# A change to a kernel

A Trainium2 kernel in raw Bass. Each change is traced through the code before it is run; then its result is given, and at the end why.

## The inputs

From the reference program:

~~~python
D_MODEL = 1024
BATCH = 1
SEQ = 512
DEPTH = 1
DEC_BATCH = 8
DEC_SEQ = 1
PAST_LEN = 4096
PAGE_SIZE = 128
D_MIX = D_MODEL
D_POOL = D_MIX // 4
D_CONV = D_MIX // 4
D_LRU = D_MIX // 2
D_IN = D_POOL + 2 * D_CONV + 2 * D_LRU
SPLITS = (D_POOL, D_POOL + D_CONV, D_POOL + 2 * D_CONV, D_POOL + 2 * D_CONV + D_LRU)
POOL_WINDOWS = (2, 4, 8, 16)
N_POOL_GROUPS = len(POOL_WINDOWS)
POOL_GROUP = D_POOL // N_POOL_GROUPS
POOL_BUF = max(POOL_WINDOWS) - 1
CONV_WIDTH = 31
CONV_BUF = CONV_WIDTH - 1
LRU_CONV_WIDTH = 4
LRU_BUF = LRU_CONV_WIDTH - 1
LRU_HEADS = 8
LRU_HEAD_DIM = D_LRU // LRU_HEADS
LRU_C = 8.0
N_EXPERTS = 32
TOP_K = 4
D_FF = D_MODEL
SWIGLU_ALPHA = 1.702
SWIGLU_LIMIT = 7.0
MOE_BLOCK = 128
RMS_EPS = 1e-6
LN_EPS = 1e-5
kernel_name = "hybrid_pool_conformer_rglru_moe_decoder_step"
~~~

The reference program's inputs, by name, type and shape:

~~~text
x_prompt: float32 [1, 512, 1024]
x_sample: float32 [8, 1, 1024]
state_pool: float32 [1, 8, 15, 256]
state_conv: float32 [1, 8, 30, 256]
state_lru_conv: float32 [1, 8, 3, 512]
state_lru_h: float32 [1, 8, 512]
c_prompt: float32 [1, 1024]
c_sample: float32 [8, 1024]
ada_w: float32 [1, 1024, 6144]
ada_b: float32 [1, 6144]
norm1_g: float32 [1, 1024]
w_in: float32 [1, 1024, 1792]
pool_w: float32 [1, 4, 64, 64]
pool_scale: float32 [1, 256]
conv_dw: float32 [1, 31, 256]
conv_b: float32 [1, 256]
conv_ln_g: float32 [1, 256]
conv_ln_b: float32 [1, 256]
lru_conv_w: float32 [1, 4, 512]
lru_conv_b: float32 [1, 512]
lru_wa: float32 [1, 8, 64, 64]
lru_ba: float32 [1, 512]
lru_wx: float32 [1, 8, 64, 64]
lru_bx: float32 [1, 512]
lru_lambda: float32 [1, 512]
w_out: float32 [1, 1024, 1024]
norm2_g: float32 [1, 1024]
router_w: float32 [1, 1024, 32]
router_b: float32 [1, 32]
moe_w_gate: float32 [1, 32, 1024, 1024]
moe_b_gate: float32 [1, 32, 1024]
moe_w_up: float32 [1, 32, 1024, 1024]
moe_b_up: float32 [1, 32, 1024]
moe_w_down: float32 [1, 32, 1024, 1024]
moe_b_down: float32 [1, 32, 1024]
final_g: float32 [1024]
~~~

## The kernel

This version passes the check below. Parts that the changes do not touch are left out, as marked.

~~~python
from contextlib import ExitStack
import concourse.bass as bass
from concourse import mybir
F32 = mybir.dt.float32
F32R = mybir.dt.float32r
I32 = mybir.dt.int32
U32 = mybir.dt.uint32
ALU = mybir.AluOpType
ACT = mybir.ActivationFunctionType
AX = mybir.AxisListType
P = 128
D = 1024
KC = D // P
SEQ, NB = 512, 8
TOK = SEQ + NB
TT = SEQ // P + 1
ROWS = [P] * (TT - 1) + [NB]
NC = NB + 1
D_POOL, D_CONV, D_LRU = 256, 256, 512
D_IN = D_POOL + 2 * D_CONV + 2 * D_LRU
# ... lines 21 to 29 left out
ADA_A = 8
WIN = D_IN // 256
ADA_B, ADA_C = 12, 4
WOUT = 4
C_WIN, C_ADAB, C_WOUT = ADA_A, ADA_A + WIN, ADA_A + WIN + ADA_B
# ... lines 35 to 43 left out
WIDTH = [width_of(r) for r in ORDER]
BLOCKS = {2: (64,), 3: (64, 32), 4: (64, 64), 5: (64, 64, 32)}
# ... lines 46 to 48 left out
D_EARLY = (1,)
T_BANKS = (6, 7, 4)
Y_BUFS, X_BUFS = 5, (1, 2)
def plan_turns():
    made, turns = set(), [[] for _ in range(E + 1)]
    for s, r in enumerate(ORDER):
        col = unit_of(r) // 2
        if col not in made:
            made.add(col)
            rows = {2: P, 3: 96, 4: P, 5: P}[WIDTH[s]]
            turns[s].append((col, rows, 0 if WIDTH[s] == 2 else 1))
        if WIDTH[s] == 5:
            turns[s - 1].append((col + 1, 32, 2))
    flat = [(s - 1, t) for s in range(E + 1) for t in turns[s]]
    return [[(n,) + t for n, (c, t) in enumerate(flat) if c == s - 1] for s in range(E + 1)], [t for _, t in flat]
TURNS, GATHERS = plan_turns()
def blocks_before(s):
    return sum(len(BLOCKS[w]) for w in WIDTH[:s])
def turns_before(s):
    return sum(len(t) for t in TURNS[:s + 1])
ALL_BLOCKS, ALL_TURNS = blocks_before(E), turns_before(E)
PRM_LOADS, CVS_LOADS, BD_LOADS, BC_LOADS = 16, 4, 14, 3
X2_SLOTS = (5, 6, 7, 1)
WIN_ORDER = [1, 2, 3, 5, 0, 4, 6]
# ... lines 73 to 78 stand in the diff
def trunk_program(nc, x_prompt, x_sample, state_pool, state_conv, state_lru_conv, state_lru_h, c_prompt, c_sample,
                  ada_w, ada_b, norm1_g, w_in, pool_w, pool_scale, conv_dw, conv_b, conv_ln_g, conv_ln_b,
                  lru_conv_w, lru_conv_b, lru_wa, lru_ba, lru_wx, lru_bx, lru_lambda, w_out, norm2_g,
                  router_w, router_b, moe_w_gate, moe_b_gate, moe_w_up, moe_b_up, moe_w_down, moe_b_down, final_g,
                  y_prompt, y_sample, pool_p, conv_p, lruc_p, lruh_p, pool_s, conv_s, lruc_s, lruh_s):
    base = -(-nc.sbuf_base // 32) * 32
    top = nc.sbuf_usable_end
    def place(start, *items):
        out, at = [], base + start
        for name, shape, dt in items:
            out.append(nc.alloc_sbuf_tensor_at(name, shape, dt, offset=at))
            n = 4
            for s in shape[1:]:
                n *= s
            at += -(-n // 32) * 32
        assert at <= top, (name, at, top)
        return out, at - base
    (w_lo, w_hi), _ = place(0, ("w_lo", [P, R_LO, CH], F32R), ("w_hi", [P, R_HI, CH], F32R))
    (raw,), X0 = place(0, ("raw", [P, 12, CH], F32))
    (stack,), SEND = place(STACK_SLOTS[0] * CH * 4, ("stack", [P, 2, 4, XW], F32))
    assert SEND <= (STACK_SLOTS[-1] + 1) * CH * 4
    (ident, id4, tri, ones, iota1, pmod, prmT, etab, iota0, ecol, krow0, kcol0, bsel, cols, task_i, cT, tokv, wts, wfull,
     adab), XC = place(
        X0, ("ident", [P, P], F32), ("id4", [P, 32], F32), ("tri", [P, P], F32), ("ones", [P, P], F32), ("iota1", [P, P], F32),
        ("pmod", [P, P], F32), ("prmT", [P, 112], F32), ("etab", [P, E + XTRA], F32),
        ("iota0", [P, COLS], F32), ("ecol", [E, P], F32), ("krow0", [E, E], F32), ("kcol0", [E, 1], F32), ("bsel", [12, 12, NC], F32),
        ("cols", [P, 64], F32), ("task_i", [1, 64], I32), ("cT", [P, KC, NC], F32), ("tokv", [P, TT, K], F32),
# ... lines 106 to 116 left out
    (modA, cv, cvs, lr, ng, c_all, st_pool, st_conv, st_lru, st_h, hf, mT, hs), Z1 = place(
        Z0, ("modA", [NC, 2048], F32), ("cv", [35, D_CONV], F32), ("cvs", [P, D_CONV], F32), ("lr", [8, D_LRU], F32), ("ng", [1, D], F32),
        ("c_all", [NC, D], F32), ("st_pool", [NB * PB, D_POOL], F32),
        ("st_conv", [NB * PB, 2, D_CONV], F32), ("st_lru", [NB * LB, D_LRU], F32), ("st_h", [NB, D_LRU], F32),
        ("hf", [P, 2, TOK], F32), ("mT", [P, 2 * KC, NC], F32), ("hs", [P, KC, NB], F32))
# ... lines 122 to 126 left out
    (bd_pool, bd_a, bd_x, modst, ng2, sT_conv, sT_pool, sT_lru, sT_h, h_tail, rc16,
     head, win_s), B1 = place(
        B0, ("bd_pool", [P, 2, P], F32), ("bd_a", [P, 4, P], F32), ("bd_x", [P, 4, P], F32), ("modst", [P, 2, P], F32), ("ng2", [P, 2, P], F32),
# ... lines 130 to 174 left out
    mod_d = nc.dram_tensor("mod_scratch", (NC, 4 * D), F32).ap()
# ... lines 176 to 179 left out
    with ctx:
        psum = ctx.enter_context(nc.psum_tensor("psum", [P, 8, 512], F32))
        bk = [psum[:, i, :] for i in range(8)]
# ... lines 183 to 189 left out
        hi_done, lo_done, chunk_used = sem("hi_done"), sem("lo_done"), sem("chunk_used")
# ... lines 191 to 201 left out
        ada_ev, modT_ps, modT_done = sem("ada_ev"), sem("modT_ps"), sem("modT_done")
        ss1_done, xn_done = sem("ss1_done"), sem("xn_done")
        xT_ps, h1_act, hT_done, xs_ps = sem("xT_ps"), sem("h1_act"), sem("hT_done"), sem("xs_ps")
        z_ps, z_ev = sem("z_ps"), sem("z_ev")
        xc_done, gates_ps, gates_done, lru_cols, lru_sqrt = (
            sem("xc_done"), sem("gates_ps"), sem("gates_done"), sem("lru_cols"), sem("lru_sqrt"))
        mix_done, sq_done, centered, ln_var, ln_sd, ln_pre, ln_sig = (
            sem("mix_done"), sem("sq_done"), sem("centered"), sem("ln_var"), sem("ln_sd"), sem("ln_pre"), sem("ln_sig"))
# ... lines 210 to 212 left out
        mod_out, bc_loaded, rs_loaded = [sem("mod_out0"), sem("mod_out1")], sem("bc_loaded"), sem("rs_loaded")
# ... lines 214 to 222 left out
        x_rows = [sem("x_rows0"), sem("x_rows1")]
        xt_ps, xg_a, xg_d, sel_done = sem("xt_ps"), sem("xg_a"), sem("xg_d"), sem("sel_done")
        glu_done, u_done, act_done, at_ps, aT_a = (
            sem("glu_done"), sem("u_done"), sem("act_done"), sem("at_ps"), sem("aT_a"))
        y_a, cur_done, cur_set, units_done = sem("y_a"), sem("cur_done"), sem("cur_set"), sem("units_done")
        y_out = [sem(f"y_out{i}") for i in range(5)]
        keys_done, ranks_ps, ids_ps = sem("keys_done"), sem("ranks_ps"), sem("ids_ps")
        e_loaded, WT_ps, WT_done, yb_ps, acc_done, out_ready, out_sent = (
            sem("e_loaded"), sem("WT_ps"), sem("WT_done"), sem("yb_ps"), sem("acc_done"), sem("out_ready"), sem("out_sent"))
        fetched = [sem(f"fetched{i}") for i in range(TT)]
        sde_done, diag_done, rows_summed = sem("sde_done"), sem("diag_done"), sem("rows_summed")
        def cvp(row, m):
            return prmT[:, 35 * m + row:35 * m + row + 1]
        def lrp(row, m):
            return prmT[:, 70 + 8 * m + row:70 + 8 * m + row + 1]
        WO_BANK = (6, 4)
        N1G = 102
        EPS, LNEPS, SSQ, RSTD, SP8, SAVE, SSQ2, SD2, WCOL = 0, 1, 2, 8, 14, 30, 32, 44, 50
        sp_2, sp_m4, half_ba, half_bx = (cols[:, SP8 + 4 * i:SP8 + 4 * i + 4] for i in range(4))
        def decay(m):
            return W[:, 8 + m, :] if m < 2 else g_lru[:, m - 2, :]
        def halves(ap):
            return ap.rearrange("p (k n) -> p k n", k=4)
        def wide(ap):
# ... lines 247 to 253 stand in the diff
            return c - ADA_A if c < C_ADAB else c - ADA_A - ADA_B
        def hi_slot(c):
            return w_hi[:, split_no(c) % R_HI, :]
        def slot_of(c):
# ... lines 258 to 263 stand in the diff
            return 12 * s - 4 if s else 0
        def gate_end(s):
            return first_chunk(s) + 4
        def up_end(s):
            return first_chunk(s) + 8
        def down_end(s):
            return first_chunk(s) + 12
        def bank_of(banks, s, b):
            w = BLOCKS[WIDTH[s]][b]
            return bk[banks[WIDTH[s]][b]][:, 0:8 * w]
        def down_bank(s, b):
            w = BLOCKS[WIDTH[s]][b]
            banks = D_EARLY if s < E - 1 and WIDTH[s + 1] == 5 else D_BANKS[WIDTH[s]]
            return bk[banks[b]][:, 0:8 * w]
        def y_uses(b):
            return len(range(b, ALL_BLOCKS, Y_BUFS))
        def yst(b):
            return yst_a[:, b, :] if b < 3 else yst_b[:, b - 3, :]
        def extras(eng, cycle):
            n = eng.value_load(task_i[0:1, N_AT:N_AT + 1], min_val=0, max_val=XTRA)
            with eng.Fori(0, XTRA // 8) as q:
                with eng.If(q * 8 < n):
                    with eng.Fori(q * 8, q * 8 + 8) as more:
                        with eng.If(more < n):
                            cycle(more)
            return n
        def wo_wait(eng, t):
            if t == TT - 1:
                eng.wait_ge(chunk_used, C_WOUT + WOUT)
            else:
                eng.wait_ge(wo_ps, t + 1)
        def by_tile(ap):
            return ap[:, 0:SEQ].rearrange("p (t c) -> p t c", c=P), ap[:, SEQ:TOK]
        block = ctx.enter_context(nc.Block())
        @block.sync
        def _(sp):
            sp.dma_start(c_all[0:NB, :], c_sample).then_inc(c_loaded, 16)
            sp.dma_start(c_all[NB:NC, :], c_prompt).then_inc(c_loaded, 16)
            sp.dma_start(adab[0:12, :], ada_b[0].rearrange("(n c) -> n c", c=512)).then_inc(adab_loaded, 16)
# ... lines 303 to 309 stand in the diff
                    .then_inc(raw_full[slot], 16)
            ada = ada_w[0].rearrange("(k p) n -> p k n", p=P)
            win = w_in[0].rearrange("(k p) n -> p k n", p=P)
            wout = w_out[0].rearrange("(k p) n -> p k n", p=P)
            def load_p(dst, src):
                sp.dma_start(dst, src).then_inc(prm_loaded, 16)
            def small_loads():
                load_p(ng[:, :], norm1_g)
                load_p(cv[0:CW, :], conv_dw[0])
                load_p(cv[31:32, :], conv_b)
                load_p(cv[32:33, :], conv_ln_g)
                load_p(cv[33:34, :], conv_ln_b)
                load_p(cv[34:35, :], pool_scale)
                load_p(lr[0:LW, :], lru_conv_w[0])
                load_p(lr[4:5, :], lru_conv_b)
                load_p(lr[5:6, :], lru_ba)
                load_p(lr[6:7, :], lru_bx)
                load_p(lr[7:8, :], lru_lambda)
                load_p(st_pool[:, :], state_pool[0].rearrange("b r c -> (b r) c"))
                for a in range(2):
                    load_p(st_conv[:, a, :], state_conv[0, 4 * a:4 * a + 4].rearrange("b r c -> (b r) c"))
                load_p(st_lru[:, :], state_lru_conv[0].rearrange("b r c -> (b r) c"))
                load_p(st_h[:, :], state_lru_h[0])
            for c in range(ADA_A):
# ... lines 334 to 340 left out
            for i, w in enumerate(WIN_ORDER):
                load(C_WIN + i, win[:, :, 256 * w:256 * w + 256])
# ... lines 343 to 350 left out
            def load_b(*cs):
                for c in cs:
                    load(C_ADAB + c, ada_half(c))
# ... lines 354 to 362 left out
            sp.wait_ge(chunk_used, C_WOUT)
            sp.dma_start(x2[:, 0:TT - 1, :], x_prompt[0].rearrange("(t p) d -> p t d", p=P)).then_inc(x2_loaded, 16)
            sp.dma_start(x2[0:NB, TT - 1, :], x_sample.rearrange("b s d -> (b s) d")).then_inc(x2_loaded, 16)
            sp.wait_ge(mod_out[0], 192)
            sp.wait_ge(mod_out[1], 192)
            for dst, src in ((g1b, 0), (sh2b, 1), (A2b, 2)):
                sp.dma_start(dst[:, :], mod_d[NB:NC, src * D:(src + 1) * D].to_broadcast([P, D])).then_inc(bc_loaded, 16)
# ... lines 370 to 380 left out
            sp.wait_ge(chunk_used, C_MOE)
            for c in range(ADA_C):
                sp.dma_start(raw[:, S_ADAC + c, :].rearrange("p (k n) -> p k n", k=4), ada_half(ADA_B + c)).then_inc(adac_full, 16)
# ... lines 384 to 398 left out
            def fetch(n, src):
                if n < 12:
                    sp.wait_ge(chunk_used, C_MOE if n < S_ADAC else C_ADAC + ADA_C)
# ... lines 402 to 409 left out
            before = None
            for s in range(E):
# ... lines 412 to 416 left out
                if s:
                    for c in range(4):
                        fetch(first_chunk(s) + 8 + c, rows_of(moe_w_down, before, c))
                before = e
            for c in range(4):
                fetch(first_chunk(E) + c, rows_of(moe_w_down, before, c))
# ... lines 423 to 430 left out
            sp.wait_ge(mod_out[0], 256)
            sp.wait_ge(mod_out[1], 256)
            for u in range(TT):
                sp.dma_start(x2e[0:ROWS[u], u, :], x2_d[u * P:u * P + ROWS[u], :]).then_inc(e_loaded, 16)
            sp.dma_start(g2b[:, :], mod_d[NB:NC, 3 * D:4 * D].to_broadcast([P, D])).then_inc(e_loaded, 16)
# ... lines 436 to 451 left out
        def _(g):
# ... lines 453 to 495 left out
            link(g.affine_select(out=bsel[:, :, :], in_=bsel[:, :, :], compare_op=ALU.is_equal, fill=0.0, base=0,
                                 pattern=[[-1, 12], [0, NC]], channel_multiplier=1))
# ... lines 498 to 513 left out
            def to_mod(n, src):
                for j in range(4):
                    g.dma_start(mod_d[:, 512 * n + P * j:512 * n + P * j + P], src[32 * j:32 * j + NC, n % 2, :])\
                        .then_inc(mod_out[n % 2], 16)
            for n in range(6):
                g.wait_ge(ada_sc if n >= 4 else ada_ev, n - 3 if n >= 4 else 5 + n)
                to_mod(n, modst)
# ... lines 521 to 551 left out
            for n in (6, 7):
                g.wait_ge(ada_ev, 3 + n)
# ... lines 554 to 570 left out
                g.wait_ge(cur_done, q * 3 + at_)
                g.sem_inc(cur_set, 1)
            def extra(q):
                g.wait_ge(xt_ps, q + ALL_TURNS)
                index(gcur0, gidx[:, bass.ds(q + MAIN, 1)], 1, q)
                rows_from(xrow[:, 0, :], gcur0[:, 0:1], P, x_rows[0])
                for b in range(2):
                    g.wait_ge(y_a, q * 2 + (ALL_BLOCKS + b + 1))
                    index(scur[b], sunit[:, bass.ds(q + MAIN, 1), b], b + 2, q)
                    rows_to(y_d, scur[b][:, 0:1], y_last, yst(X_BUFS[b]), y_out[X_BUFS[b]])
            g.wait_ge(xt_ps, ALL_TURNS)
            g.wait_ge(x_rows[0], 16 * len(range(0, ALL_TURNS, 2)))
            extras(g, extra)
            g.wait_ge(old_rows, 48)
        @block.scalar
        def _(act):
            ac = nc.scalar
            n_chain = [0]
            def link(ins):
                n_chain[0] += 1
                ins.then_inc(act_chain, 1)
                act.wait_ge(act_chain, n_chain[0])
            def hi(c):
                slot, use = slot_of(c)
# ... lines 595 to 601 stand in the diff
                for r in range(4):
                    n = len(range(r, CW, 4))
                    act.dma_start(cvs[32 * r:32 * r + n, :], conv_dw[0, r:CW:4, :]).then_inc(cvs_loaded, 16)
                act.wait_ge(bd_zero, 1)
                for j in range(2):
                    q = slice(64 * j, 64 * j + 64)
                    for dst, src in ((bd_a, lru_wa), (bd_x, lru_wx), (bd_pool, pool_w)):
                        act.dma_start(dst[q, :, q], src[0].rearrange("(m j) i o -> j i m o", j=2)[j]).then_inc(bd_loaded, 16)
                for q in range(8):
                    act.dma_start(ng2[32 * (q % 4):32 * (q % 4) + 32, q // 4, :],
                                  norm2_g[:, P * q:P * q + P].to_broadcast([32, P])).then_inc(bd_loaded, 16)
            act.wait_ge(c_loaded, 32)
            ac.activation(modA[0:NC, 0:D], c_all[:, :], ACT.Sigmoid).then_inc(silu_done, 1)
            block_loads()
            def small_parameters():
                act.wait_ge(prm_ps, 1)
                link(ac.activation(prmT[:, 0:110], bk[6][:, 0:110], ACT.Copy))
                act.wait_ge(st_ps, 1)
                ac.activation(sT_pool[:, :, :].rearrange("p a b -> p (a b)"), bk[5][:, 0:240], ACT.Copy)
                ac.activation(sT_lru[:, :, :].rearrange("p a b -> p (a b)"), bk[5][:, 240:336], ACT.Copy)
                ac.activation(sT_h[:, :, :].rearrange("p a b -> p (a b)"), bk[5][:, 336:368], ACT.Copy)
                link(ac.activation(sT_conv[:, :, :].rearrange("p a b -> p (a b)"), bk[7][:, 0:480], ACT.Copy))
                link(ac.activation(cols[:, SP8:SP8 + 4], prmT[:, 77:78 + 24:8], ACT.Abs))
                ac.activation(cols[:, SP8 + 4:SP8 + 8], cols[:, SP8:SP8 + 4], ACT.Exp, scale=-1.0).then_inc(prm_done, 1)
# ... lines 626 to 633 left out
            for n in range(4):
                act.wait_ge(chunk_used, 2 * n + 2)
                if n == 0:
                    act.wait_ge(cT_done, 1)
                for j in range(4):
                    last = ac.activation(modA[:, 512 * n + P * j:512 * n + P * j + P], bk[n % 2][32 * j:32 * j + NC, 0:P],
                                         ACT.Copy)
                last.then_inc(ada_ev, 1)
# ... lines 642 to 645 left out
            hi(C_WIN)
            act.wait_ge(modT_done, 1)
            for k in range(KC):
# ... lines 649 to 651 left out
                ac.activation(hf[:, k % 2, 0:SEQ], bk[3 + k % 2], ACT.Identity, scale=mT[:, KC + k, NB:NC],
                              bias=mT[:, k, NB:NC])\
                    .then_inc(h1_act, 1)
            for i in range(1, 4):
                hi(C_WIN + i)
# ... lines 657 to 675 left out
            def evict(i):
                for j in range(2):
# ... lines 678 to 683 left out
                    elif tile_ >= 6:
                        ac.activation(two(x_lru[:, tile_ - 6, LB:LB + TOK]), src, ACT.Copy).then_inc(z_ev, 1)
                    elif tile_ >= 4:
                        ac.activation(two(sg_conv[:, tile_ - 4, :]), src, ACT.Tanh, scale=0.5).then_inc(z_ev, 1)
                    elif tile_ >= 2:
                        ac.activation(two(v_conv[:, tile_ - 2, :]), src, ACT.Copy, scale=0.5).then_inc(z_ev, 1)
                    else:
                        ac.activation(two(u_pool[:, tile_, PB:PB + TOK]), src, ACT.Copy).then_inc(z_ev, 1)
            evict(0)
            evict(1)
            hi(C_WIN + 4)
            evict(2)
            act.wait_ge(conv_ps, 2)
            for m in range(2):
                ac.activation(W[:, 6 + m, 0:SEQ], bk[4 + m], ACT.Identity, bias=cvp(31, m)).then_inc(conv_ev, 1)
            hi(C_WIN + 5)
            evict(3)
            hi(C_WIN + 6)
            gates(0)
            gates(1)
            roots(0)
            roots(1)
            evict(4)
            for m in range(2):
                act.wait_ge(centered, m + 1)
                act.wait_ge(mix_done, m + 2)
                ac.activation(W[:, 8 + m, :], W[:, 6 + m, :], ACT.Square).then_inc(sq_done, 1)
            evict(5)
# ... lines 712 to 732 stand in the diff
            ada_rows(2)
            ada_rows(3)
            hi(C_WOUT)
            hi(C_WOUT + 1)
            hi(C_WOUT + 2)
            hi(C_WOUT + 3)
            act.wait_ge(tail_ps, 1)
            act.wait_ge(o_split, 4)
            act.wait_ge(oT_done, 4)
            ac.activation(tail[0:23, 0:256], bk[0][0:23, 0:256], ACT.Copy)
            ac.activation(tail[0:38, 256:512], bk[0][0:38, 256:512], ACT.Copy)
            ac.activation(tail[0:11, 512:1024], bk[1][0:11, :], ACT.Copy)
            ac.activation(tail[0:9, 1024:1536], bk[2][0:9, :], ACT.Copy).then_inc(tail_read, 1)
            act.wait_ge(tail_read, 1)
            for dst, src in ((pool_p[0, 0], tail[0:15, 0:256]), (pool_s[0, :, PB - 1, :], tail[15:23, 0:256]),
                             (conv_p[0, 0], tail[0:30, 256:512]), (conv_s[0, :, CB - 1, :], tail[30:38, 256:512]),
                             (lruc_p[0, 0], tail[0:3, 512:1024]), (lruc_s[0, :, LB - 1, :], tail[3:11, 512:1024]),
                             (lruh_p[0], tail[0:1, 1024:1536]), (lruh_s[0], tail[1:9, 1024:1536])):
                act.dma_start(dst, src).then_inc(tail_out, 16)
            def sq2(t, n):
                r = ROWS[t]
                act.wait_ge(x2_done, 2 * t + n + 1)
                link(ac.activation(bk[1][0:r, :], x2[0:r, t, 512 * n:512 * n + 512], ACT.Square,
                                   accum_out=cols[0:r, SSQ2 + 2 * t + n:SSQ2 + 2 * t + n + 1]))
            for t in range(TT):
# ... lines 758 to 770 left out
                ac.activation(h2T[:, :, 0:r], psum[:, 2:4, :].rearrange("p a (k r) -> p (a k) r", k=4)[:, :, 0:r],
                              ACT.Copy).then_inc(h2T_done, 1)
# ... lines 773 to 775 left out
            for n in range(2):
                act.wait_ge(chunk_used, C_ADAC + 2 * n + 2)
                ac.activation(modst2[:, n, :], bk[n][:, 0:P], ACT.Copy).then_inc(ada_ev, 1)
            for b in range(2):
                act.wait_ge(mod_out[b], 256)
# ... lines 781 to 784 left out
            def x_low(x, rows, count):
                act.wait_ge(xt_ps, count)
                ac.activation(x[:, 0:4, 0:rows], bk[6].rearrange("p (k n) -> p k n", k=4)[:, :, 0:rows], ACT.Copy)\
                    .then_inc(xg_a, 1)
            def y_rows(s):
                act.wait_ge(m_used, down_end(s + 1))
                for b, w in enumerate(BLOCKS[WIDTH[s]]):
# ... lines 792 to 794 left out
                    ac.activation(yst(n % Y_BUFS)[:, 0:8 * w], down_bank(s, b), ACT.Copy).then_inc(y_a, 1)
            def a_turned(blocks, before, q=None):
                for b, w in enumerate(blocks):
                    act.wait_ge(at_ps, before + b + 1 if q is None else q * 2 + (before + b + 1))
                    ac.activation(aT[:, b, 0:w // 16, :].rearrange("p a b -> p (a b)"), bk[T_BANKS[b]][:, 0:8 * w], ACT.Copy)\
# ... lines 800 to 810 left out
            ac.activation(WT[:, 0:4, :].rearrange("p a b -> p (a b)"), bk[0][0:E, :], ACT.Copy)
            ac.activation(WT[:, 4, :], bk[1][0:E, 0:P], ACT.Copy).then_inc(WT_done, 1)
# ... lines 813 to 815 left out
            ac.activation(yst(last % Y_BUFS), down_bank(E - 1, 0), ACT.Copy).then_inc(y_a, 1)
            def extra(q):
# ... lines 818 to 821 left out
                for b in range(2):
                    act.wait_ge(y_out[X_BUFS[b]], q * 16 + 16 * y_uses(X_BUFS[b]))
                    ac.activation(yst(X_BUFS[b]), bk[2 + b], ACT.Copy).then_inc(y_a, 1)
            def diagonals(i, t):
                r = ROWS[t]
                for j in range(BY_PE[i]):
                    ac.activation(diag[0:r, i, j, 0:r], ident[0:r, 0:r], ACT.Copy, scale=wts[0:r, t, j:j + 1])\
# ... lines 829 to 842 left out
        def _(dve):
# ... lines 844 to 876 left out
            v.tensor_tensor(c_all[:, :], c_all[:, :], modA[0:NC, 0:D], ALU.mult).then_inc(cT_ps, 1)
            dve.wait_ge(cT_ps, 2)
            src = bk[4][:, 0:KC * NC].rearrange("p (k c) -> p k c", k=KC)
# ... lines 880 to 888 left out
            link(v.tensor_copy(mT[:, :, :], bk[2][:, 0:16 * NC].rearrange("p (a c) -> p a c", a=16)))
            link(v.tensor_scalar(mT[:, 8:16, :], mT[:, 8:16, :], 1.0, None, ALU.add))
            v.tensor_tensor(mT[:, 8:16, :], mT[:, 8:16, :], prmT[:, N1G:N1G + 8].unsqueeze(2).to_broadcast([P, 8, NC]),
# ... lines 892 to 904 left out
            lo(C_WIN)
# ... lines 906 to 909 left out
            for i in range(1, 4):
                lo(C_WIN + i)
# ... lines 912 to 919 left out
                    link(v.scalar_tensor_tensor(o[:, 0:SEQ], x_lru[:, m, k:k + SEQ], lrp(k, m), o[:, 0:SEQ],
                                                ALU.mult, ALU.add))
                    sam = S[:, :, k] if k < LB else x_lru[:, m, LB + SEQ:LB + TOK]
                    ins = v.scalar_tensor_tensor(o[:, SEQ:TOK], sam, lrp(k, m), o[:, SEQ:TOK], ALU.mult, ALU.add)
                    if k < LW - 1:
                        link(ins)
                ins.then_inc(xc_done, 1)
            def before_root(m):
                xc, ii = W[:, m % 2, :], W[:, 4 + m % 2, :]
                dve.wait_ge(gates_done, m + 1)
                link(v.scalar_tensor_tensor(ii, ii, 1.0, xc, ALU.add, ALU.mult))
                v.tensor_scalar(cols[:, SAVE + m % 2:SAVE + m % 2 + 1], ii[:, 0:1], 0.5, None, ALU.mult)
            def after_root(m):
                xc, q, ii = decay(m), W[:, 2 + m % 2, :], W[:, 4 + m % 2, :]
                dve.wait_ge(lru_sqrt, m + 1)
                link(v.scalar_tensor_tensor(ii, xc, 1.0, ii, ALU.add, ALU.mult))
                link(v.tensor_tensor(ii, ii, q, ALU.mult))
                link(v.tensor_copy(ii[:, 0:1], cols[:, SAVE + m % 2:SAVE + m % 2 + 1]))
                link(v.tensor_tensor_scan(q[:, 0:SEQ], xc[:, 0:SEQ], ii[:, 0:SEQ], 0.0, ALU.mult, ALU.add))
                link(v.tensor_tensor(q[:, SEQ:TOK], xc[:, SEQ:TOK], sT_h[:, m, :], ALU.mult))
                link(v.tensor_tensor(q[:, SEQ:TOK], q[:, SEQ:TOK], ii[:, SEQ:TOK], ALU.add))
                v.tensor_copy(h_tail[:, m, :], q[:, SEQ - 1:TOK]).then_inc(mix_done, 1)
            def lru_out(m):
                j = m % 2
# ... lines 944 to 950 stand in the diff
                v.tensor_tensor(oT[:, :, 1, 4 + m, :], rows, oT[:, :, 0, 4 + m, :].bitcast(F32), ALU.subtract)\
                    .then_inc(oT_done, 1)
            def pool_sums(m):
                dve.wait_ge(z_ev, 9 + m)
                dve.wait_ge(pads_done, 1)
                cs = sg_conv[:, :, :].rearrange("p a b -> p (a b)")
                d, inv = v_conv[:, m, :], cols[:, WCOL + m:WCOL + m + 1]
                S = sT_pool[:, m, :].rearrange("p (b r) -> p b r", b=NB)
                link(v.memset(cs[:, 0:1], 0.0))
                link(v.tensor_tensor_scan(cs[:, 1:1 + PB + SEQ], ones[:, 0:1].to_broadcast([P, PB + SEQ]),
                                          u_pool[:, m, 0:PB + SEQ], 0.0, ALU.mult, ALU.add))
                for q, w in ((slice(0, 64), (2, 8)[m]), (slice(64, P), (4, 16)[m])):
                    link(v.tensor_tensor(d[q, 0:SEQ], cs[q, 16:16 + SEQ], cs[q, 16 - w:16 - w + SEQ], ALU.subtract))
                    link(v.tensor_reduce(win_s[q, m, :], S[q, :, PB - (w - 1):PB], AX.X, ALU.add))
                link(v.tensor_tensor(win_s[:, m, :], win_s[:, m, :], u_pool[:, m, PB + SEQ:PB + TOK], ALU.add))
                link(v.tensor_tensor(head[:, :], d[:, 0:16], rc16[:, m, :], ALU.mult))
                link(v.scalar_tensor_tensor(d[:, 16:SEQ], d[:, 16:SEQ], inv, u_pool[:, m, PB + 16:PB + SEQ],
                                            ALU.mult, ALU.subtract))
                link(v.tensor_tensor(d[:, 0:16], head[:, :], u_pool[:, m, PB:PB + 16], ALU.subtract))
                v.scalar_tensor_tensor(d[:, SEQ:TOK], win_s[:, m, :], inv, u_pool[:, m, PB + SEQ:PB + TOK],
                                       ALU.mult, ALU.subtract).then_inc(pool_d_done, 1)
                dve.wait_ge(pool_d_done, m + 1)
            dve.wait_ge(pads_done, 1)
            dve.wait_ge(z_ev, 4)
# ... lines 975 to 977 left out
            lo(C_WIN + 4)
# ... lines 979 to 989 left out
            def center():
                dve.wait_ge(mu_ps, 1)
                for m in range(2):
                    v.scalar_tensor_tensor(two(W[:, 6 + m, :]), pair(4), -1.0 / D_CONV, two(W[:, 6 + m, :]),
                                           ALU.mult, ALU.add).then_inc(centered, 1)
            def normalize():
                dve.wait_ge(centered, 2)
                dve.wait_ge(ln_sd, 1)
                link(v.reciprocal(W[:, 8, :], W[:, 8, :]))
                for m in range(2):
                    link(v.tensor_tensor(W[:, 6 + m, :], W[:, 6 + m, :], W[:, 8, :], ALU.mult))
                for m in range(2):
                    v.tensor_scalar(W[:, 6 + m, :], W[:, 6 + m, :], cvp(32, m), cvp(33, m), ALU.mult, ALU.add)\
                        .then_inc(ln_pre, 1)
            def o_split_of(kk, src):
                rows, samples = by_tile(src)
                link(v.tensor_copy(oT[:, :, 0, kk, :], rows))
                link(v.tensor_copy(oS[:, kk, :], samples))
                v.tensor_tensor(oT[:, :, 1, kk, :], rows, oT[:, :, 0, kk, :].bitcast(F32), ALU.subtract)\
                    .then_inc(o_split, 1)
            def split_conv():
                for m in range(2):
                    dve.wait_ge(ln_sig, m + 1)
                    link(v.tensor_scalar(W[:, 6 + m, :], W[:, 6 + m, :], 0.5, None, ALU.mult))
                    link(v.scalar_tensor_tensor(W[:, 6 + m, :], W[:, 8 + m, :], 1.0, W[:, 6 + m, :], ALU.add, ALU.mult))
                    o_split_of(2 + m, W[:, 6 + m, :])
            def split_pool():
                for m in range(2):
# ... lines 1018 to 1024 stand in the diff
                    .then_inc(ada_sc, 1)
            short_conv(0)
            short_conv(1)
            conv_samples()
            lo(C_WIN + 5)
            before_root(0)
            before_root(1)
            lo(C_WIN + 6)
            after_root(0)
            center()
            after_root(1)
            pool_sums(0)
            pool_sums(1)
            normalize()
            short_conv(2)
            short_conv(3)
            lru_out(0)
            lru_out(1)
            before_root(2)
            before_root(3)
            split_conv()
            after_root(2)
            lru_out(2)
            scale_rows(4)
# ... lines 1049 to 1196 left out
            for b in range(2):
                dve.wait_ge(mod_out[b], 256)
# ... lines 1199 to 1204 left out
            def activate(blocks, before, q=None):
                for b, w in enumerate(blocks):
                    dve.wait_ge(u_done, before + b + 1 if q is None else q * 2 + (before + b + 1))
                    dve.wait_ge(glu_done, before + b + 1 if q is None else q * 2 + (before + b + 1))
# ... lines 1209 to 1258 left out
        def _(pe):
# ... lines 1260 to 1268 left out
            for k in range(KC):
                last = turn(bk[4][:, NC * k:NC * k + NC], c_all[:, k * P:k * P + P], NC)
            last.then_inc(cT_ps, 1)
            def small_parameters():
                pe.wait_ge(prm_loaded, 16 * PRM_LOADS)
                pe.wait_ge(cvs_loaded, 16 * CVS_LOADS)
                for m in range(2):
                    turn(bk[6][:, 35 * m:35 * m + 35], cv[:, m * P:m * P + P], 35)
                for m in range(4):
                    turn(bk[6][:, 70 + 8 * m:78 + 8 * m], lr[:, m * P:m * P + P], 8)
                for k in range(KC):
                    last = turn(bk[6][:, N1G + k:N1G + k + 1], ng[:, k * P:k * P + P], 1)
                for r in range(4):
                    for mg in range(8):
                        q = slice(32 * r, 32 * r + 8)
                        last = mm(bk[6][32 * r:32 * r + 32, 128 + 8 * mg:136 + 8 * mg],
                                  cvs[q, 32 * mg:32 * mg + 32], ident[q, q], start=True, stop=True)
                last.then_inc(prm_ps, 1)
                for m in range(2):
                    turn(bk[5][:, 120 * m:120 * m + 120], st_pool[:, m * P:m * P + P], 120)
                for m in range(4):
                    turn(bk[5][:, 240 + 24 * m:264 + 24 * m], st_lru[:, m * P:m * P + P], 24)
                    turn(bk[5][:, 336 + 8 * m:344 + 8 * m], st_h[:, m * P:m * P + P], 8)
                for m in range(2):
                    for a in range(2):
                        last = turn(bk[7][:, 240 * m + 120 * a:240 * m + 120 * a + 120],
                                    st_conv[:, a, m * P:m * P + P], 120)
                last.then_inc(st_ps, 1)
            def chunk(c):
# ... lines 1298 to 1304 stand in the diff
                    pe.wait_ge(ada_sc, n - 9)
# ... lines 1306 to 1311 stand in the diff
                for kh in range(2):
                    if c >= C_ADAC:
                        slot = S_ADAC + c - C_ADAC + kh
                        pe.wait_ge(adac_full, 16 * ADA_C)
                    else:
                        slot, use = slot_of(c + kh)
                        pe.wait_ge(raw_full[slot], 16 * (use + 1))
                    for k in range(4):
                        for j in range(4):
                            last = mm(outs[j], cT[:, 4 * kh + k, :], raw[:, slot, 512 * k + P * j:512 * k + P * j + P],
                                      start=False, stop=(kh == 1 and k == 3))
                    last.then_inc(chunk_used, 1)
            pe.wait_ge(adab_loaded, 16)
            for n in range(4):
                if n == 1:
                    small_parameters()
                ada_block(n, 2 * n)
            pe.wait_ge(ada_ev, 4)
            for m in range(16):
                last = turn(bk[2][:, NC * m:NC * m + NC], modA[:, m * P:m * P + P], NC)
            last.then_inc(modT_ps, 1)
            pe.wait_ge(xn_done, TT)
            pe.wait_ge(prm_done, 1)
            for k in range(KC):
                last = turn(bk[5][:, NB * k:NB * k + NB], x1[0:NB, TT - 1, k * P:k * P + P], NB)
# ... lines 1337 to 1343 left out
            def first_tile():
                whi, wlo = wide(hi_slot(C_WIN)), wide(w_lo[:, SLOT[C_WIN], :])
                pe.wait_ge(hi_done, 1)
                outs = [psum[:, h, 0:TOK // 2] for h in range(2)]
                qs = [slice(TOK // 2 * h, TOK // 2 * h + TOK // 2) for h in range(2)]
                for k in range(KC):
                    pe.wait_ge(hT_done, k + 1)
                    for h in range(2):
                        mm(outs[h], whi[:, k, 0:P], hT_hi[:, k, qs[h]], start=(k == 0), stop=False)
                        mm(outs[h], whi[:, k, 0:P], hT_lo[:, k, qs[h]], start=False, stop=False)
                pe.wait_ge(lo_done, 1)
                for h in range(2):
                    for k in range(KC):
                        last = mm(outs[h], wlo[:, k, 0:P], hT_hi[:, k, qs[h]], start=False, stop=(k == KC - 1))
                last.then_inc(z_ps, 1)
            def z_tiles(i):
                if i == 0:
                    first_tile()
                whi, wlo = chunk(C_WIN + i)
                whi, wlo = wide(whi), wide(wlo)
                for j in range(1 if i == 0 else 0, 2):
# ... lines 1365 to 1374 left out
                    last.then_inc(chunk_used if j else z_ps, 1)
# ... lines 1376 to 1381 left out
            def gates(m):
# ... lines 1383 to 1386 left out
                elif m == 2:
                    pe.wait_ge(centered, 2)
# ... lines 1389 to 1401 left out
                    for g4 in range(4):
                        last = mm(bk[4 + m][32 * g4:32 * g4 + 32, :], wdiag[:, m, g4, j, :], stack[:, m, g4, 4 * j:4 * j + SEQ],
                                  start=(j == 0), stop=(j == 7))
                last.then_inc(conv_ps, 1)
            def pool_mix(m):
                pe.wait_ge(pool_d_done, m + 1)
                pe.wait_ge(gates_done, 4)
                for h in range(2):
                    last = mm(psum[:, 4 + 2 * m + h, 0:TOK // 2], bd_pool[:, m, :],
                              v_conv[:, m, TOK // 2 * h:TOK // 2 * h + TOK // 2], start=True, stop=True)
                last.then_inc(pool_ps, 1)
            z_tiles(0)
            z_tiles(1)
            z_tiles(2)
            convolve(0)
            convolve(1)
            z_tiles(3)
            gates(0)
            gates(1)
            z_tiles(4)
            pe.wait_ge(conv_done, 2)
            pe.wait_ge(conv_ev, 2)
            pe.wait_ge(gates_done, 2)
            channel_sums(4, 6).then_inc(mu_ps, 1)
# ... lines 1426 to 1437 stand in the diff
            pe.wait_ge(ada_sc, 2)
            pe.wait_ge(mix_done, 5)
            for m in range(2):
                turn(bk[0][0:23, m * P:m * P + P], u_pool[:, m, PB + SEQ - PB:PB + TOK], P)
                turn(bk[0][0:38, 256 + m * P:256 + m * P + P], a_conv[:, m, CB + SEQ - CB:CB + TOK], P)
            for m in range(4):
                turn(bk[1][0:11, m * P:m * P + P], x_lru[:, m, LB + SEQ - LB:LB + TOK], P)
                last = turn(bk[2][0:9, m * P:m * P + P], h_tail[:, m, :], P)
            last.then_inc(tail_ps, 1)
            pe.wait_ge(o_split, 4)
            pe.wait_ge(oT_done, 4)
            pe.wait_ge(pool_in, 2)
            def project_out(t):
                r = ROWS[t]
                if t >= 2:
                    pe.wait_ge(x2_done, 2 * (t - 2) + 2)
                for n in range(2):
                    for kh in range(2):
                        whi, wlo = chunk(C_WOUT + 2 * n + kh)
                        for k in range(4):
                            q = slice(512 * k, 512 * k + 512)
                            kk = 4 * kh + k
                            ohi, olo = oT[:, t, 0, kk, :], oT[:, t, 1, kk, :]
                            last = three(bk[WO_BANK[t % 2] + n][0:r, :], ohi, olo, whi[:, q], wlo[:, q],
                                         kk == 0, kk == KC - 1)
                last.then_inc(wo_ps, 1)
            def project_samples():
                pe.wait_ge(x2_done, 2 * (TT - 3) + 2)
                for kk in range(KC):
                    parts = [chunk(C_WOUT + 2 * n + kk // 4) for n in range(2)]
                    for hl in range(2):
                        for j in range(4):
# ... lines 1470 to 1473 left out
                            if kk == KC - 1 and hl == 1:
                                last.then_inc(chunk_used, 1)
# ... lines 1476 to 1520 left out
            for n in range(ADA_C // 2):
                ada_block(10 + n, C_ADAC + 2 * n)
# ... lines 1523 to 1549 left out
            def project(mat, outs, widths, parts, slot0, full):
                for out, w in zip(outs, widths):
                    bias(out, mat, w)
                for j in range(4):
                    slot = (slot0 + j) % NBUF
                    pe.wait_ge(m_full[slot], full(j))
                    for size in (64, 32)[::(1, -1)[j % 2]]:
                        for kk in range(2):
                            for out, w, (x, at_) in zip(outs, widths, parts):
# ... lines 1559 to 1562 left out
            def down(outs, widths, slot0, full):
                for j in range(4):
                    slot = (slot0 + j) % NBUF
                    pe.wait_ge(m_full[slot], full(j))
                    for size in (64, 32)[::(1, -1)[j % 2]]:
                        for kk in range(2):
                            k = 2 * j + kk
                            for b, (out, w) in enumerate(zip(outs, widths)):
# ... lines 1571 to 1587 left out
            pe.wait_ge(ada_ev, 10)
            turn_rows(0, GATHERS[0][1], 16, None, None)
            for s in range(E):
                c0, widths, before = first_chunk(s), BLOCKS[WIDTH[s]], blocks_before(s)
# ... lines 1592 to 1599 left out
                if s:
                    pe.wait_ge(aT_a, before)
                project(1, [bank_of(U_BANKS, s, b) for b in range(len(widths))], widths, parts_of(s), c0 + 4, full_at(c0 + 4))
                for n, _, rows, _ in TURNS[s + 1]:
                    turn_rows(n % 2, rows, 16 * (n // 2 + 1), before if before else None, n)
                if s:
                    pe.wait_ge(glu_done, before + len(widths))
                    down([down_bank(s - 1, b) for b in range(len(BLOCKS[WIDTH[s - 1]]))], BLOCKS[WIDTH[s - 1]],
                         c0 + 8, full_at(c0 + 8))
                pe.wait_ge(act_done, before + len(widths))
# ... lines 1610 to 1690 left out
~~~

## The check

Each version is built for the chip and then run in the instruction-level simulator with its race detector on. The run must end, and the outputs must be finite and agree with the reference within bounds. A version can fail by a data race, a semaphore race, a deadlock, NaN or inf, wrong values, a read of memory that it has not written, or a refusal by the build. The simulator fills memory that was never written with NaN and refuses most reads of bytes that still belong to an earlier tile. The race detector takes semaphore waits and drains, with what follows from them, as order. Queue order serves between TensorE's matmuls and transposes, except in the row-tile case below; on another engine it does not order a compute instruction's write after an earlier compute instruction's read, whatever the distance. It also counts as data races, when nothing orders them, two engines on one PSUM bank and 32-partition quadrant, reads included; two matmuls from different row tiles of one tiling mode into one bank and quadrant; and two Pool instructions in which different Q7 cores both read or both write the same 16 partitions, the cores being counted from each operand's start partition. A wait on an engine's compute instruction covers its earlier compute instructions. Most reads of SBUF or PSUM bytes last written under another tensor's name are refused, padding included.

## Change 1, to the kernel above

~~~diff
--- before.py
+++ after.py
@@ -73,6 +73,7 @@
 SLOT = ([0, 1, 2, 3, 4, 5, 6, 7] + [0, 1, 2, 3, 4, 0, 1] + [2, 5, 6, 7, 3, 4, 0, 1, 5, 6, 7, 1]
         + [2, 3, 4, 0])
 C_ADAC, S_ADAC = C_MOE, 8
+EARLY = 4
 STACK_SLOTS = (5, 6, 7)
 XW = SEQ + 28
 RMS_EPS, LN_EPS = 1e-6, 1e-5
@@ -247,7 +248,7 @@
             return ap.rearrange("p (k n) -> p k n", k=KC)
         def z_wait(eng, z):
             if z % 2:
-                eng.wait_ge(chunk_used, C_WIN + z // 2 + 1)
+                eng.wait_ge(chunk_used, turn_of(C_WIN + z // 2) + 1)
             else:
                 eng.wait_ge(z_ps, z // 2 + 1)
         def split_no(c):
@@ -258,6 +259,10 @@
             return SLOT[c], SLOT[:c].count(SLOT[c])
         def slot_before(c):
             return max(b for b in range(c) if SLOT[b] == SLOT[c])
+        def turn_of(c):
+            if c == C_WIN + WIN - 1:
+                return c + EARLY
+            return c - 1 if C_ADAB <= c < C_ADAB + EARLY else c
         def buf(n):
             return raw[:, n, :] if n < 12 else raw2[:, n - 12, :]
         def first_chunk(s):
@@ -303,7 +308,7 @@
             def load(c, src):
                 slot = SLOT[c]
                 if c >= R_LO:
-                    sp.wait_ge(chunk_used, slot_before(c) + 1)
+                    sp.wait_ge(chunk_used, turn_of(slot_before(c)) + 1)
                 if c >= ADA_A and slot in STACK_SLOTS:
                     sp.wait_ge(conv_ps, 2)
                 sp.dma_start(raw[:, slot, :].rearrange("p (k n) -> p k n", k=src.shape[1]), src)\
@@ -595,7 +600,7 @@
                 act.wait_ge(raw_full[slot], 16 * (use + 1))
                 if split_no(c) >= R_HI:
                     before = c - R_HI if c < C_WOUT else c - R_HI - ADA_B
-                    act.wait_ge(chunk_used, before + 1)
+                    act.wait_ge(chunk_used, turn_of(before) + 1)
                 ac.activation(hi_slot(c), raw[:, slot, :], ACT.Copy).then_inc(hi_done, 1)
             def block_loads():
                 act.wait_ge(cvs_zero, 1)
@@ -712,21 +717,21 @@
             act.wait_ge(ln_var, 1)
             ac.activation(two(W[:, 8, :]), pair(6), ACT.Sqrt, scale=1.0 / D_CONV,
                           bias=cols[:, LNEPS:LNEPS + 1]).then_inc(ln_sd, 1)
+            def ada_rows(n):
+                act.wait_ge(chunk_used, turn_of(C_ADAB + 2 * n + 1) + 1)
+                if n >= 2:
+                    act.wait_ge(mod_out[n % 2], 64 * (n // 2))
+                ac.activation(modst[:, n % 2, :], bk[4 + n if n < 2 else n % 2][:, 0:P], ACT.Copy).then_inc(ada_ev, 1)
+            ada_rows(0)
+            ada_rows(1)
             evict(6)
             gates(2)
             gates(3)
             roots(2)
             roots(3)
-            def ada_rows(n):
-                act.wait_ge(chunk_used, C_ADAB + 2 * n + 2)
-                if n >= 2:
-                    act.wait_ge(mod_out[n % 2], 64 * (n // 2))
-                ac.activation(modst[:, n % 2, :], bk[n % 2][:, 0:P], ACT.Copy).then_inc(ada_ev, 1)
-            ada_rows(0)
             for m in range(2):
                 act.wait_ge(ln_pre, m + 1)
                 ac.activation(W[:, 8 + m, :], W[:, 6 + m, :], ACT.Tanh, scale=0.5).then_inc(ln_sig, 1)
-            ada_rows(1)
             for m in range(2):
                 act.wait_ge(pool_ps, m + 1)
                 ac.activation(two(sg_conv[:, m, :]), pair(4 + 2 * m), ACT.Copy, scale=cvp(34, m)).then_inc(pool_in, 1)
@@ -944,7 +949,7 @@
                 dve.wait_ge(z_ev, (7, 8, 13, 14)[m])
                 dve.wait_ge(mix_done, m + 2)
                 link(v.tensor_tensor(W[:, 4 + j, :], W[:, 2 + j, :], g_lru[:, m, :], ALU.mult))
-                dve.wait_ge(chunk_used, C_WIN + WIN)
+                dve.wait_ge(chunk_used, turn_of(C_WIN + WIN - 1) + 1)
                 rows, samples = by_tile(W[:, 4 + j, :])
                 link(v.tensor_copy(oT[:, :, 0, 4 + m, :], rows))
                 link(v.tensor_copy(oS[:, 4 + m, :], samples))
@@ -1018,7 +1023,7 @@
                     dve.wait_ge(pool_in, m + 1)
                     o_split_of(m, sg_conv[:, m, :])
             def scale_rows(n):
-                dve.wait_ge(chunk_used, C_ADAB + 2 * n + 2)
+                dve.wait_ge(chunk_used, turn_of(C_ADAB + 2 * n + 1) + 1)
                 dve.wait_ge(bd_loaded, 16 * BD_LOADS)
                 dve.wait_ge(mod_out[n % 2], 64 * (n // 2))
                 v.scalar_tensor_tensor(modst[:, n % 2, :], bk[n % 2][:, 0:P], 1.0, ng2[:, n - 4, :], ALU.add, ALU.mult)\
@@ -1298,7 +1303,7 @@
                 pe.wait_ge(lo_done, split_no(c) + 1)
                 return hi_slot(c), w_lo[:, SLOT[c], :]
             def ada_block(n, c):
-                outs = [bk[n % 2][32 * j:32 * j + NC, 0:P] for j in range(4)]
+                outs = [bk[n if n in (4, 5) else n % 2][32 * j:32 * j + NC, 0:P] for j in range(4)]
                 if n == 0:
                     pe.wait_ge(cT_done, 1)
                 if n >= 10:
@@ -1306,6 +1311,8 @@
                 elif 2 <= n < 4 or n >= 6:
                     pe.wait_ge(ada_ev, n - 1)
                 if n == 4:
+                    pe.wait_ge(centered, 2)
+                if n == 6:
                     pe.wait_ge(z_ev, 14)
                 for j in range(4):
                     mm(outs[j], bsel[:, n, :], adab[0:12, P * j:P * j + P], start=True, stop=False)
@@ -1426,12 +1433,15 @@
             z_tiles(5)
             pe.wait_ge(sq_done, 2)
             channel_sums(6, 8).then_inc(ln_var, 1)
+            for n in range(EARLY // 2):
+                ada_block(4 + n, C_ADAB + 2 * n)
             z_tiles(6)
+            pe.wait_ge(ada_ev, 6)
             gates(2)
             gates(3)
-            for n in range(ADA_B // 2):
+            for n in range(EARLY // 2, ADA_B // 2):
                 ada_block(4 + n, C_ADAB + 2 * n)
-                if n == 0:
+                if n == EARLY // 2:
                     pool_mix(0)
                     pool_mix(1)
             pe.wait_ge(ada_ev, 8)
~~~

### Trace

1. The hunks, in the diff's order.
- `EARLY = 4`: a new constant.
- `z_wait`: the odd-tile threshold on `chunk_used` goes through `turn_of`.
- `turn_of(c)`: 14 -> 18, 15..18 -> 14..17, any other c unchanged.
- `load`: the wait that frees a raw slot goes through `turn_of`.
- `hi`: the wait that frees a `w_hi` slot goes through `turn_of`.
- Scalar queue: `ada_rows(0)` and `ada_rows(1)` move ahead of `evict(6)` and read banks 4 and 5.
- `lru_out`, `scale_rows`: thresholds through `turn_of`.
- `ada_block`: n = 4, 5 write banks 4, 5. n = 4 waits for `centered` 2, and the `z_ev` 14 wait moves to n = 6.
- TensorE order: blocks 4 and 5 precede `z_tiles(6)`, then a wait for `ada_ev` 6. The later loop starts at 2, and `pool_mix` follows block 6.

2. Constants. D_IN = 256 + 512 + 1024 = 1792, so WIN = 7, C_WIN = 8, C_ADAB = 15, C_WOUT = 27. TensorE now consumes chunk 13, then 15, 16, 17, 18, then 14, then 19. `chunk_used` is 14 after chunk 13. It reaches 15, 16, 17, 18 after chunks 15 to 18, 19 after chunk 14, and 20 after chunk 19. `turn_of(15)+1` = 15, `turn_of(18)+1` = 18, `turn_of(14)+1` = 19 and `turn_of(19)+1` = 20. All match, and all increments come from one engine in order.

3. Are raw slots freed by the right count? SLOT for 15..26 is 2,5,6,7,3,4,0,1,5,6,7,1, and for 27..30 it is 2,3,4,0.
- Load 15 follows chunk 10 and waits 11.
- Loads 16, 17, 18 follow chunks 5, 6, 7 and also wait `conv_ps` 2.
- Loads 19, 20, 21 follow 11, 12, 13 and wait 12, 13, 14.
- Load 22 (slot 1) follows 14 and waits 19.
- Loads 23, 24, 25 follow 16, 17, 18 and wait 16, 17, 18.
- Load 26 follows 22 and waits 23.
- Loads 27..30 follow 15, 19, 20, 21 and wait 15, 20, 21, 22.

Each equals the count after the last reader.

4. Can load 22 block the loads that TensorE needs before chunk 14? It now waits for 19, which needs chunks 15 to 18 loaded. With increasing arguments to `load_b`, loads 15..18 precede it and wait at most for 11 and `conv_ps` 2. `convolve(1)` runs after `z_tiles(2)`, before any of this. The call order of `load_b` is left out. No printed line puts 22 ahead of 18, so this stays a residual risk.

5. `w_hi` slots. `split_no(30)` is 10. The formula `c - R_HI - ADA_B` names a chunk at or below 14 only if R_HI >= 4. With 4, `hi(27..30)` follow chunks 11, 12, 13, 14 and wait 12, 13, 14, 19. `hi(14)` follows chunk 10. These are right. `w_lo` reuse by 27..30 takes slots 2, 3, 4, 0, last used by chunks 10, 11, 12, 13. `raw_full` of loads 27..30 implies `chunk_used` of at least 15, later than all of those.

6. Bank 4 and 5 before block 4. `channel_sums(4, 6)` writes them, and `center` on VectorE reads `pair(4)` twice, each read incrementing `centered`. Block 4 waits for `centered` 2 before its first matmul. Earlier scalar readers of banks 4 and 5 are behind `conv_ev` 2 and `gates_done` 2, awaited before `channel_sums(4, 6)`. Block 5 has no wait of its own, but the same wait stands before it on the TensorE queue. The Sqrt read of `pair(6)` lies in banks 6 and 7, so it cannot collide with these writes.

7. Are the unwritten rows readable? `ada_rows(0)` copies all 128 partitions of bank 4, columns 0:128, while each quadrant gets 9 rows. The other rows hold the channel sums, which were read across partitions by `center` and are finite. The Trainium skill's PSUM page says `first_mm` clears bits and not data, per bank and quadrant. The four `outs[j]` sit in four different quadrants, so no group clears another's bits. `to_mod` sends only rows 32j to 32j+8.

8. Reads of the blocks. `ada_rows(0)` waits `turn_of(16)+1` = 16, which is the last matmul of block 4, and reads bank 4. `ada_rows(1)` waits `turn_of(18)+1` = 18 and reads bank 5. While the first is read, TensorE may be writing bank 5, a different bank. `ada_ev` was 4 after the first four blocks, so these make 5 and 6. GpSimd waits `5+n` for n = 0, 1, so the counts hold.

9. Banks 4 and 5 after block 5. `z_tiles(6)` comes first. `first_tile` uses banks 0 and 1; the banks of the other tiles are left out. Convolution and gate work occupy the upper banks in between z tiles, consistent with z tiles below 4. `pe.wait_ge(ada_ev, 6)` stands before `gates(2)`, the next upper-bank writer, so both copies are complete.

10. Banks 0 and 1 after the z tiles. Block 6 writes bank 0. It waits `ada_ev` 5 and then `z_ev` 14, so all fourteen evictions are done. Block 7 writes bank 1 behind the same wait. Blocks 8 and 9 wait `ada_ev` 7 and 8, which are `ada_rows(2)` and `ada_rows(3)` reading banks 0 and 1. `scale_rows(4)` and the tail keep their order, and thresholds from chunk 19 upward are unchanged.

11. `pool_mix` now follows block 6. It waits `pool_d_done` and `gates_done` 4 itself and writes banks 4 to 7. Blocks 4 and 5 in those banks were read before `gates(2)`. Its readers on ScalarE come after the Tanh pair, and block 6 does not need them: `ada_ev` 5 is long reached and `evict(6)` is ahead of them.

12. Cycle search. TensorE at block 4 needs `centered` 2, reached on VectorE after `lo(C_WIN + 6)` and `after_root(0)`, both fed by work already issued (`hi(C_WIN + 6)`, `roots(0)`). ScalarE at `ada_rows(0)` has already issued `evict(5)`, the squares and the Sqrt. `z_tiles(6)` therefore finds the earlier evictions done and needs `lo_done` 7, also done. VectorE then stops in `lru_out(0)` for 19, which needs blocks 4 and 5 and chunk 14. None of them needs anything that VectorE issues later. `short_conv(2)` and `short_conv(3)` precede `lru_out(0)`, so `gates(2)` has its input. No cycle appears.

13. Is `modst` free so early? It is placed between `bd_x` and `ng2`, both loaded near the start, and no printed line uses its bytes under another name. `ada_rows(2)` and `(3)` still wait `mod_out` 64 before overwriting.

14. Does a reader of chunk 14 keep the old count 15? Two printed ones, `z_wait` for tile 13 and `lru_out`, now wait 19, as do load 22 in step 3 and `hi(30)` in step 5. `lru_out(0)` stands ahead of every `oT` write on VectorE, so the hT operands stay until `z_tiles(6)` ends. Any further wait in omitted lines cannot be judged.

15. Weighing. The riskiest new access is block 4's write to bank 4 just after the mean is read there, closed by `pe.wait_ge(centered, 2)`. The return to the gates is closed by `pe.wait_ge(ada_ev, 6)`. The renumbering is consistent at every printed wait. The omitted `load_b` order and omitted `chunk_used` waits leave doubt. The forecast is a pass.

Verdict before the run: it passes the check (chance of passing: 86 in 100).

### Result

The version passed the check.

## Why change 1 passed

A near version failed with a data race:

~~~text
PsumBankConflict: PSUM bank conflict (core 0): Activation READ(psum) and the earlier PE WRITE(psum) both use PSUM bank 2, partitions 0-31, and nothing orders them: the earlier instruction is PE instruction #1054 and engine Activation is only synchronized with PE instructions through #1044.
Prior Instruction I-5811 :  PE Matmult out=[dt.float32@psum_set+1024:[[4096, 128], [1, 260]]] in=[dt.float32r@hT_hi_73_set+1560:[[4160, 128], [1, 260]], dt.float32r@w_hi_50_set+4992:[[8192, 128], [1, 128]]] start_tensor_calc=False stop_tensor_calc=False tile_size=(128, 128) tile_position=(0, 0) 
[cut]
~~~

From that version to this one:

~~~diff
--- before.py
+++ after.py
@@ -249,5 +249,5 @@
         def z_wait(eng, z):
             if z % 2:
-                eng.wait_ge(chunk_used, C_WIN + z // 2 + 1)
+                eng.wait_ge(chunk_used, turn_of(C_WIN + z // 2) + 1)
             else:
                 eng.wait_ge(z_ps, z // 2 + 1)
~~~

TensorE now consumes chunks 15 to 18 before chunk 14, while `chunk_used` only counts. The weakest place is therefore a wait that takes the count as a chunk number. For tile z = 13, `z_wait` computes `turn_of(14) + 1` = 19, the count after `z_tiles(6)`.

The near version kept `C_WIN + z // 2 + 1` = 15. Block 4 reaches that after its first half. ScalarE has by then passed `ada_rows(1)`, which waits for 18, so 15 holds nothing back in `evict(6)`.

The message fits. Its write starts at float 1024 of `psum`, bank 2. The `w_hi` offset 4992 is 2·2048 + 3·256 + 128: slot 2, k = 3, second tile. Slot 2 is chunk 14's, `split_no` 6 mod 4; chunk 10 used it too, but tile 5's threshold is 11 in both versions. With `hT_hi` offset 1560 = 3·520, this is tile 13's accumulation. The order that Activation had, through PE #1044, is likely tile 12's `z_ps`.

That a read of a bank another engine writes needs an order is the check's rule; the Trainium skill's PSUM page says such a collision raises an error and mostly gives wrong data. Before block 4, banks 4 and 5 are already held by `pe.wait_ge(sq_done, 2)`, since ScalarE's squares wait for `centered` 1 and 2; the added `pe.wait_ge(centered, 2)` repeats that order. After block 5 the printed guard is `pe.wait_ge(ada_ev, 6)`. Dropping either added wait is not run.

On a chip. No chip run of this version is shown, and a pass in the simulator leaves that open.

The trace in hindsight. The forecast was right. Step 2's counts with step 14's 19 for tile 13 decided it, and the near run confirms that threshold. Step 15 ranked bank 4 as riskiest, which no run tests by removal.

No step's verdict on safety was found false, but step 15 credits the wrong line: the write to bank 4 after the mean is read was already ordered by `pe.wait_ge(sq_done, 2)`, so `pe.wait_ge(centered, 2)` is not what closes it. Step 6 misses the same point.

Step 4 (the `load_b` order), step 9 (the z tile banks), step 5 (R_HI at least 4) and step 14 (further waits) rested on left-out lines. The pass settles the load order and the omitted waits for the simulator. The message puts tile 13 in bank 2, and its row of 8192 with slots of 2048 gives R_HI = 4.

To carry over. When work is reordered under one counting semaphore, recompute every threshold that names a moved item, and check that a value already reached by other work cannot let a PSUM reader through early.
